# A change to a kernel

A Trainium2 kernel in raw Bass. Each change is traced through the code before it is run; then its result is given, and at the end why.

## The inputs

From the reference program:

~~~python
D_MODEL = 1024
BATCH = 1
SEQ = 1024
DEPTH = 1
MIX_WIDTH = D_MODEL
PLE_DIM = 256
DA_WIDTH = MIX_WIDTH // 2
DA_HEADS = 4
DA_V_DIM = DA_WIDTH // DA_HEADS
DA_HEAD_DIM = DA_V_DIM // 2
ROT_DIM = DA_HEAD_DIM // 4
ROPE_THETA = 500000.0
Q_BLOCK = 128
HG_WIDTH = MIX_WIDTH - DA_WIDTH
HG_HEADS = 4
HG_KEY_DIM = HG_WIDTH // HG_HEADS
HG_VAL_DIM = HG_WIDTH // HG_HEADS
CHUNK = 64
D_FF = 2816
CONV_WIDTH = 3
EPS = 1e-6
IN_SPLIT_SIZES = (
    DA_HEADS * 2 * DA_HEAD_DIM,
    DA_HEADS * 2 * DA_HEAD_DIM,
    DA_HEADS * DA_V_DIM,
    HG_HEADS * HG_KEY_DIM,
    HG_HEADS * HG_KEY_DIM,
    HG_HEADS * HG_KEY_DIM,
    HG_HEADS * HG_VAL_DIM,
    HG_HEADS * HG_VAL_DIM,
)
IN_COLS = sum(IN_SPLIT_SIZES)
IN_SPLIT_POINTS = tuple(int(c) for c in np.cumsum(IN_SPLIT_SIZES)[:-1])
HEAD_DIM = 64
CONV_HEADS = 4
ATTN_HEADS = 8
SGU_HEADS = 4
CONV_W = CONV_HEADS * HEAD_DIM
ATTN_W = ATTN_HEADS * HEAD_DIM
SGU_W = SGU_HEADS * HEAD_DIM
D_MIX = CONV_W + ATTN_W + SGU_W
def setup_inputs(seed=0):
    out = dict(first_inputs(seed))
    for name, value in second_inputs(seed + 1).items():
        if name != "x":
            out[name + "_2"] = value
    return out
def setup_inputs(seed=0):
    import zlib
    import numpy as np
    out = dict(_drawn_inputs(seed))
    spreads = {}
    factors = {'lam_q1': 64.0,
     'hg_lb_gamma': 3.104,
     'ffn_conv_b': 5.149,
     'norm_ple_g': 6.537,
     'q_norm_g_2': 5.144,
     'k_norm_g_2': 7.132,
     'sgu_norm_g_2': 6.376,
     'sgu_b_2': 4.696,
     'norm3_g_2': 36.358}
    for name, (base, spread) in spreads.items():
        noise = np.random.default_rng([zlib.crc32(name.encode()), seed]).standard_normal(out[name].shape)
        drawn = base * np.exp(spread * noise) if base else spread * noise
        out[name] = jnp.asarray(drawn.astype(out[name].dtype))
    for name, factor in factors.items():
        out[name] = (out[name] * factor).astype(out[name].dtype)
    return out
~~~

## The kernel

This version passes the check below. Parts that the changes do not touch are left out, as marked.

~~~python
import itertools
from contextlib import ExitStack
import numpy as np
import concourse.bass as bass
from concourse import mybir
F32 = mybir.dt.float32
F32R = mybir.dt.float32r
I32 = mybir.dt.int32
ALU = mybir.AluOpType
ACT = mybir.ActivationFunctionType
AX_X = mybir.AxisListType.X
P = 128
T = 1024
# ... lines 14 to 19 left out
HEADS = 4
# ... lines 21 to 42 left out
U_DA = 0
U_HG = U_DA + 3 * HEADS
U_OUT = U_HG + 5 * HEADS
# ... lines 46 to 66 left out
SPREAD = tuple(range(N_DA, N_HG + HEADS - 1))
# ... lines 68 to 91 left out
class Plan:
    def __init__(self, turn, n_pairs, depths, prior, orders):
# ... lines 94 to 108 left out
        self.index = {kind: n for n, kind in enumerate(self.kinds)}
        self.depth_of = {m: jj for ms in self.groups for jj, m in enumerate(ms)}
        self.group_of = {m: g for g, ms in enumerate(self.groups) for m in ms}
        self.slot = [[o for first, o in orders if n >= first][-1][n % 4] for n in range(self.entries)]
        self.before = [max([m for m in range(n) if self.slot[m] == self.slot[n]], default=None)
                       for n in range(self.entries)]
# ... lines 115 to 120 left out
        for g, ms in enumerate(self.groups):
# ... lines 122 to 152 left out
        for ms in self.groups:
            for jj, m in enumerate(ms):
# ... lines 155 to 198 left out
def da_fill(h):
    return (U_DA + 3 * h + 4, 3) if h + 1 < HEADS else (U_HG + 1, 2)
# ... lines 201 to 210 left out
def hg_fill(h):
    return (U_HG + 5 * (h + 1), 3)
def hg_slots(h):
    steps = filling(*hg_fill(h), 1)[0]
    counts = (5, 6, 3, 3, 2, 3, 2, 4, 2, 1, 2, 1, 2, 3, 2, 2, 2, 3)
    slots = [[steps.pop(0) for _ in range(n)] for n in counts]
    return slots
def out_fill():
    steps = filling(U_OUT, KT, 1, HEADS, 0, 51)[0]
    counts = (2, 5, 4, 3, 3, 3, 3, 3, 3, 3, 3, 3, 2, 3, 2, 2, 2, 2)
    return [[steps.pop(0) for _ in range(n)] for n in counts]
def out_bank(j, hf):
    return 6 + hf if j % 2 and j < 6 else hf
def out_tail():
    return [filling(U_OUT, KT, 1, HEADS, a, b)[0] for a, b in ((51, 55), (55, 60), (60, 64))]
def sb_fill(p):
    return (U_SB + 3 * (p + 1), 3)
def sb_slots(p):
    n = 2 * NSEG + 2
    if p + 1 == HEADS:
        return filling(*sb_fill(p), n)
    steps = filling(*sb_fill(p), 1)[0]
    counts = [3] * 8 + [2] * 4 + [1] * 4 + [2] * 2 + [1] * 8
    return [[steps.pop(0) for _ in range(m)] for m in counts]
S_SUM = 13
def bass_two_blocks(nc, io):
    ctx = ExitStack()
    with ctx:
        def at(name, cols, off, dt=F32, parts=P):
            shape = [parts, *cols] if isinstance(cols, tuple) else [parts, cols]
            return nc.alloc_sbuf_tensor_at(name, shape, dt, offset=SBUF_BASE + off)
        def sem(name):
            return ctx.enter_context(nc.semaphore(name))
        KB = 1024
        a_hi = at("a_hi", (KT, T), 0, F32R)
        a_lo = at("a_lo", (KT, T), 32 * KB, F32R)
        b_hi = at("b_hi", (KT, T), 64 * KB, F32R)
        b_lo = at("b_lo", (KT, T), 96 * KB, F32R)
        x = at("x", (KT, T), 128 * KB)
        mix = at("mix", (KT, T), 128 * KB)
        w_raw = at("w_raw", (2, T), 160 * KB)
        w_hi = at("w_hi", (2, T), 168 * KB, F32R)
        w_lo = at("w_lo", (2, T), 176 * KB, F32R)
        rstd = at("rstd", T, 184 * KB)
        TMP = 188 * KB
        pad_a = at("pad_a", (2, 1032), TMP)
        sq = at("sq", (2, 1032), TMP)
        c_buf = at("c_buf", T, TMP + 8256)
        ss = at("ss", T, TMP + 8256 + 4096)
        CST = TMP + 8256 + 8192
        ident = at("ident", P, CST)
        cst = at("cst", 104, CST + 512)
        vec = at("vec", NVEC, CST + 928)
        VEC_END = CST + 928 + (4 * NVEC + 31) // 32 * 32
        der = at("der", NDER, VEC_END)
        SM_END = VEC_END + (4 * NDER + 31) // 32 * 32
        rows = at("rows", (2, 16), SM_END)
        dsum = at("dsum", (2, 2, KT), SM_END + 128)
        rsm = at("rsm", P, SM_END + 256)
        guard = at("guard", P, SM_END + 256 + 512)
        one = cst[:, 0:1]
        invf = cst[:, 4:5]
        lower_rows, upper_rows = cst[:, 72:104], cst[:, 56:88]
# ... lines 274 to 280 stand in the diff
        mg_hi = [at(f"mg_hi{k}", T, S0 + o * KB, F32R) for k, o in enumerate((8, 12, 36, 52))]
        mg_lo = [at(f"mg_lo{k}", T, S0 + o * KB, F32R) for k, o in enumerate((4, 32, 48, 24))]
        dq = [at("dq_even", (2, T), S0), at("dq_odd", (2, T), 144 * KB)]
        dqs = [[at(f"dqs{m}_even", T, (152 + 4 * m) * KB, F32R) for m in range(2)],
               [at(f"dqs{m}_odd", T, TMP + 8256 + 4096 * m, F32R) for m in range(2)]]
        dkk = [[at(f"dkk{m}_even", T, S0 + (53 + 4 * m) * KB, F32R) for m in range(2)],
               [at(f"dkk{m}_odd", T, TMP + 4096 * m, F32R) for m in range(2)]]
        dkl = [at("dkl_even", T, S0 + 4 * KB, F32R), at("dkl_odd", T, 148 * KB, F32R)]
        dqz = [at("dqz0", T, S0 + 28 * KB, F32R), at("dqz1", T, S0 + 36 * KB, F32R)]
        dv = at("dv", T, S0 + 8 * KB)
        dvt = at("dvt", (KT, P), S0 + 12 * KB)
        de0 = at("de0", (2, T), S0 + 16 * KB)
        de1 = at("de1", T, S0 + 24 * KB)
        dwt = at("dwt", (2, HALF), S0 + 32 * KB)
        cosm = at("cosm", T, S0 + 40 * KB)
        sinm = at("sinm", T, S0 + 44 * KB)
        ang = at("ang", T, S0 + 49 * KB)
        ang2 = at("ang2", (2, 64), S0 + 53 * KB)
        ang0 = at("ang0", 64, S0 + 53 * KB + 512)
        third_hi = at("third_hi", T, S0 + 24 * KB, F32R)
        third_lo = at("third_lo", T, S0 + 32 * KB, F32R)
        other_q = dvt[:, :, :].rearrange("p c e -> p (c e)")
        posi = at("posi", 64, S0 + 57 * KB, mybir.dt.int32)
        turns_ = at("turns_", (3, 64), S0 + 58 * KB)
        turn_ = [turns_[:, n, :] for n in range(3)]
        hq = [at("hq_even", T, S0), at("hq_odd", T, TMP)]
        hz = [[at("hzf_even", T, S0 + 4 * KB), at("hzb_even", T, S0 + 8 * KB)],
              [at("hzf_odd", T, TMP + 4 * KB), at("hzb_odd", T, TMP + 8256 + 4096)]]
        hv = at("hv", T, S0 + 12 * KB)
        hg = at("hg", T, S0 + 16 * KB)
        hvt = at("hvt", (KT, P), S0 + 20 * KB)
        hk = at("hk", (2, T), S0 + 24 * KB)
        hf_ = at("hf", (2, T), S0 + 32 * KB)
        hqd = at("hqd", (2, T), S0 + 40 * KB)
        hdec = at("hdec", 2 * (T - 8), S0 + 48 * KB)
        hatt = at("hatt", T, S0 + 56 * KB)
        hkd = at("hkd", (KT, P), S0 + 60 * KB)
        hkd_flat = hkd[:, :, :].rearrange("p c e -> p (c e)")
        hmask = at("hmask", (LEVELS, P), TMP + 8256, I32)
        def decays(l):
            if l == 0:
                return hf_, 0
            return hdec, 2 * (T - (T >> (l - 1)))
        def strided(tile, first, *dims):
            whole = tile[:, :, :] if len(tile.shape) == 3 else tile[:, :]
            return bass.AP(tensor=whole.tensor, offset=first, ap=[whole.ap[0], *dims])
        def diagonal(tile, r):
            return tile[:, :].rearrange("p (c t) -> p c t", t=P)[:, :, 32 * r:32 * r + 32]
        def halves(tile, l, first, n):
            hs = 1 << l
            return strided(tile, first, [2 * hs, n // (2 * hs)], [T + hs, 2], [1, hs])
        sk = [at("sk_even", (2, T), S0), at("sk_odd", (2, T), 128 * KB)]
        sv = at("sv", T, S0 + 8 * KB)
        svt = at("svt", (KT, P), S0 + 12 * KB)
        sb = at("sb", (4, HALF), S0 + 16 * KB)
        sa = at("sa", (4, HALF), S0 + 24 * KB)
        srem = at("srem", (2, T + 8), S0 + 32 * KB)
        sw = at("sw", (4, HALF), S0 + 41 * KB)
        swt = at("swt", (4, HALF), S0 + 49 * KB)
        hsm = at("hsm", T // 4, S0 + 57 * KB)
# ... lines 341 to 351 left out
        p_raw = [at(f"p_raw{k}", T, S0 + o * KB) for k, o in enumerate((32, 56))]
        e_hi = at("e_hi", (PT, T), S0 + 40 * KB, F32R)
        e_lo_ = [at(f"e_lo_{k}", T, S0 + o * KB, F32R) for k, o in enumerate((32, 56))]
# ... lines 355 to 359 left out
        class Operands:
            def __init__(self, name, places, squares, ring_at, stage_at, raw_at, sum_at):
                self.comb = [[at(f"{name}_comb{n}{j}", (4, HALF), pl[n] * KB, F32R) for n in range(2)]
                             for j, pl in enumerate(places)]
                self.stage = [at(f"{name}_stage{j}", (4, HALF), pl[1] * KB) for j, pl in enumerate(places)]
                self.lower = [[at(f"{name}_lower{n}{j}", T, pl[2 + n] * KB, F32R) for n in range(2)]
                              for j, pl in enumerate(places)]
                self.first = [[at(f"{name}_first{n}{j}", HALF, pl[4 + n] * KB, F32R) for n in range(2)]
                              for j, pl in enumerate(places)]
                self.square = [at(f"{name}_square{t}", T, squares[t] * KB) for t in range(2)]
                self.ring = [[at(f"{name}_ring{n}{r}", (3, HALF), o[n] * KB, F32R) for n in range(2)]
                             for r, o in enumerate(ring_at)]
                self.wait_ = [at(f"{name}_wait{r}", (3, HALF), o * KB) for r, o in enumerate(stage_at)]
                self.raw = [quarter] + [[at(f"{name}_raw{jj}{i}", HALF, o * KB)[:, :] for i, o in enumerate(os)]
                                        for jj, os in enumerate(raw_at)]
                self.sums = [asum, chunk] + [at(f"{name}_sum{jj}", HALF, o * KB) for jj, o in enumerate(sum_at)]
# ... lines 376 to 397 left out
        def last_first(of):
            if of is of1:
# ... lines 400 to 415 left out
        def banks(a, n=2):
            return ps[:, a:a + n, :].rearrange("p a b -> p (a b)")
        gate_row, conv, upper = banks(5), banks(5), ps[:, 7, :]
# ... lines 419 to 422 left out
        factors = nc.dram_tensor("factors", (len(SPREAD), KT, P), F32, kind="Internal").ap()
# ... lines 424 to 428 left out
        w_split = sem("w_split")
# ... lines 430 to 445 left out
        fac_in = sem("fac_in")
# ... lines 447 to 487 left out
        decayed = sem("decayed")
# ... lines 489 to 539 left out
        f_hi = sem("f_hi")
        f_lo = sem("f_lo")
# ... lines 542 to 550 left out
        sv_ready = sem("sv_ready")
        qk2_ready = sem("qk2_ready")
        g_sq = sem("g_sq")
        g_done = sem("g_done")
        qk_high = sem("qk_high")
        a_free = sem("a_free")
        qk_low = sem("qk_low")
        e_mm = sem("e_mm")
        e_out = sem("e_out")
        block = ctx.enter_context(nc.Block())
        @block.sync
        def _(sp_):
            for k in range(KT):
                sp_.dma_start(x[:, k, :], io["x"][:, k, :]).then_inc(x_in[k], 16)
                if k < 2:
                    sp_.dma_start(w_raw[:, k, :], io["w_mix"][k]).then_inc(w_in[k], 16)
                elif k == 2:
                    sp_.dma_start(ident[:, :], io["ident"]).then_inc(param_in, 16)
            def load_mix(u):
                sp_.wait_ge(w_split, u - 1)
                sp_.dma_start(w_raw[:, u % 2, :], io["w_mix"][u]).then_inc(w_in[u % 2], 16)
            for u in range(2, 5):
                load_mix(u)
            for n, order in enumerate((2, 0, 1)):
                sp_.wait_ge(cs_ready, n + 1)
                sp_.dma_start(rope[order].rearrange("f (b t) -> (f b) t", t=64), turn_[order][:, :]
                              ).then_inc(cs_out, 16)
            sp_.wait_ge(cs_clear, 3)
            sp_.wait_ge(cs_out, 48)
            for n, m, r in ((2, sinm, 0), (0, sinm, 8), (2, sinm, 64), (0, sinm, 72), (1, cosm, 0),
                            (1, cosm, 8), (1, cosm, 64), (1, cosm, 72)):
                sp_.dma_start(m[r:r + 8, :], rope[n]).then_inc(cs_in, 16)
            sp_.wait_ge(acc_free, half_no(U_DA, 1))
            for r in (0, 64):
                sp_.dma_start(ang[r:r + 8, :], dq[0][r + 8:r + 16, 1, :]).then_inc(swapped, 16)
                sp_.dma_start(ang[r + 8:r + 16, :], dq[0][r:r + 8, 1, :]).then_inc(swapped, 16)
            def swap_rows(h, i):
                t = 1 - i
                sp_.wait_ge(acc_free, half_no(U_DA + 3 * h + i, 1))
                if i:
                    sp_.wait_ge(qk_ready, 2 * h + 1)
                elif h > 1:
                    sp_.wait_ge(st_sum, N_DA + h - 1)
                else:
                    sp_.wait_ge(qk_ready, 2)
                for r in (0, 64):
                    sp_.dma_start(ang[r:r + 8, :], dq[h % 2][r + 8:r + 16, t, :]).then_inc(swap_dma, 16)
                    sp_.dma_start(ang[r + 8:r + 16, :], dq[h % 2][r:r + 8, t, :]).then_inc(swap_dma, 16)
            def pad_queries(h):
                sp_.wait_ge(qk_high, 4 * h + 4)
                sp_.wait_ge(scored, 2 * KT * h)
                for m in range(2):
                    r = slice(64 * m, 64 * m + 64)
                    sp_.dma_start(dqz[m][r, :].bitcast(F32), dqs[h % 2][m][r, :].bitcast(F32)).then_inc(z_in, 16)
            def spread_factors(n):
                i = SPREAD.index(n)
                sp_.wait_ge(st_inv, n + 1)
                sp_.dma_start(factors[i], rsm[0:P:16, :]).then_inc(fac_out, 16)
                sp_.wait_ge(fac_out, 16 * (i + 1))
# ... lines 610 to 616 stand in the diff
                load_mix(u)
            for h in range(1, HEADS):
                swap_rows(h, 0)
                load_mix(U_DA + 3 * h + 4)
                if h > 1:
                    spread_factors(N_DA + h - 2)
                swap_rows(h, 1)
                load_mix(U_DA + 3 * h + 5)
                pad_queries(h)
                load_mix(U_DA + 3 * h + 6)
            spread_factors(N_DA + HEADS - 2)
            def weights(name, u0, n, cols=(T, T), first=0, skip=0):
                src = io[name]
                def load(i, s, u):
                    sp_.wait_ge(w_split, u - 1)
                    sp_.dma_start(w_raw[:, s, 0:cols[s]],
                                  src[bass.ds(2 * i + s + skip, 1), :, 0:cols[s]].rearrange("u p n -> (u p) n")
                                  ).then_inc(w_in[s], 16)
                with sp_.Fori(first, n // 2, 1) as i:
                    for s in range(2):
                        load(i, s, u0 + 2 * i + s)
            def load_quarter(ff, name, q, i):
                if q == 0 and i % 2 and ff.turn == 0:
                    sp_.wait_ge(w_split, U_OUT)
                elif q == 0:
                    sp_.wait_ge(w_split, (U_PLE, U_PLE2)[ff.turn] - 1 + i // 2)
                elif i == 0:
                    sp_.wait_ge(s_ready, ff.sum_no["pair", q - 1, E_S2])
                elif i == 1:
                    sp_.wait_ge(s_ready, ff.sum_no["pair", q - 1, E_S4])
                    if q == 1:
                        sp_.wait_ge(e_lo, ff.entry(0, E_A12) + 1)
                elif i == 2:
                    sp_.wait_ge(e_lo, ff.entry(q - 1, E_S3) + 1)
                else:
                    sp_.wait_ge(e_lo, ff.entry(q - 1, E_A22) + 1)
                    sp_.wait_ge(s_ready, ff.sum_no["pair", q - 1, E_S1])
                sp_.dma_start(quarter[i], io[name][2 * q + i // 2, :, i % 2 * HALF:(i % 2 + 1) * HALF]
                              ).then_inc(quarter_in[i], 16)
            for u in range(U_HG + 4, U_OUT):
                if u > U_HG + 5 and (u - U_HG) % 5 == 1:
                    spread_factors(N_HG + (u - U_HG) // 5 - 2)
                load_mix(u)
            for k in range(2 * KT):
                u = U_OUT + k
                sp_.wait_ge(w_split, u - 1)
                sp_.dma_start(w_raw[:, u % 2, 0:HALF], io["w_out"][k]).then_inc(w_in[u % 2], 16)
                if k == 0:
                    spread_factors(N_HG + HEADS - 2)
                if k == 1:
                    sp_.wait_ge(acc_full, half_no(U_OUT - 1, 1))
                if 1 <= k <= KT:
                    sp_.dma_start(xpart[k - 1][:, :], io["x"][:, KORD[k - 1], :]).then_inc(x_in[k - 1], 16)
                if k == 4:
                    load_quarter(FF1, "w_gu", 0, 3)
                    load_quarter(FF1, "w_gu", 0, 1)
            def load_down(ff, of, name, m, i):
                g, jj = ff.group_of[m], ff.depth_of[m]
                q = ff.n_pairs - 1
# ... lines 676 to 735 left out
            def feed_forward_weights(ff, of, first, second, p_name, emb_name, u0):
# ... lines 737 to 762 left out
                for g, ms in enumerate(ff.groups):
                    for at_ in range(7):
                        load_block(ff, of, 7 * g + at_ + 4)
                        i = {0: 3, 2: 0, 3: 2, 5: 1}.get(at_)
                        if i is not None and g + 1 < len(ff.groups):
# ... lines 768 to 776 left out
            def spread_qk_factors(p):
# ... lines 778 to 781 left out
                for t in range(2):
                    for hh in range(2):
                        src = qk_factors[p - 1, :, 2 * t + hh, :].rearrange("(o r) c -> o r c", o=1)
                        sp_.dma_start(spread_qk[64 * hh:64 * hh + 64, t, :].rearrange("p (r c) -> p r c", r=4),
                                      src.to_broadcast([64, 4, T // 4])).then_inc(qk_fac_in, 16)
            for u in range(U_SB, U_OUT2):
# ... lines 788 to 790 left out
                sp_.wait_ge(w_split, u - 1)
# ... lines 792 to 799 left out
        def _(pool):
# ... lines 801 to 809 left out
            def split(u0, n, cols=(T, T)):
                def one_unit(u, s, turn, high_there, calm=None):
                    if not high_there:
# ... lines 813 to 816 left out
                        nc.gpsimd.tensor_tensor(w_hi[:, s, 0:cols[s]], w_raw[:, s, 0:cols[s]],
                                                zero.to_broadcast([P, cols[s]]), ALU.add).then_inc(w_hi_done, 1)
# ... lines 819 to 821 left out
                    nc.gpsimd.tensor_tensor(w_lo[:, s, 0:cols[s]], w_raw[:, s, 0:cols[s]],
                                            w_hi[:, s, 0:cols[s]].bitcast(F32), ALU.subtract).then_inc(w_split, 1)
                if u0 == 0:
                    for u in range(n, U_HG + 5):
# ... lines 826 to 830 left out
            def split_ahead(u):
# ... lines 832 to 834 left out
                nc.gpsimd.tensor_tensor(w_hi[:, s, :], w_raw[:, s, :], zero.to_broadcast([P, T]),
                                        ALU.add).then_inc(w_hi_done, 1)
                pool.wait_ge(w_hi_done, u + 1)
                nc.gpsimd.tensor_tensor(w_lo[:, s, :], w_raw[:, s, :], w_hi[:, s, :].bitcast(F32),
                                        ALU.subtract).then_inc(w_split, 1)
# ... lines 840 to 846 left out
            def lows_and_sums(ff, u0, cols, q):
                for u in range(u0, u0 + KT):
                    s = u % 2
                    pool.wait_ge(w_hi_done, u + 1)
                    nc.gpsimd.tensor_tensor(w_lo[:, s, 0:cols], w_raw[:, s, 0:cols],
                                            w_hi[:, s, 0:cols].bitcast(F32), ALU.subtract).then_inc(w_split, 1)
# ... lines 853 to 861 left out
            def feed_forward(ff, of, u0):
                tt = nc.gpsimd.tensor_tensor
                def unit_low(u):
                    pool.wait_ge(w_hi_done, u + 1)
                    tt(w_lo[:, u % 2, :], w_raw[:, u % 2, :], w_hi[:, u % 2, :].bitcast(F32),
                       ALU.subtract).then_inc(w_split, 1)
# ... lines 868 to 934 left out
                for ms in ff.groups:
                    for lows_of, sums_of in ((E_A22, E_S1), (E_A11, E_S3), (E_S1, E_S2), (E_A12, None),
# ... lines 937 to 939 left out
                        if sums_of is not None:
# ... lines 941 to 946 left out
            def first_low(u, hi, lo):
                pool.wait_ge(w_hi_done, u + 1)
                nc.gpsimd.tensor_tensor(lo, w_raw[:, u % 2, :], hi.bitcast(F32), ALU.subtract).then_inc(w_split, 1)
            pool.wait_ge(w_split, 1)
# ... lines 951 to 956 left out
            pool.wait_ge(w_split, U_OUT)
# ... lines 958 to 969 left out
        def _(pe):
            mm = nc.tensor.matmul
            def k_step(u, hf, k, s, hi, lo, nk, bank=None, free=None, at_=None):
                bank = hf if bank is None else bank
                n = k if at_ is None else at_
                if n == 0 and hf == 0:
                    pe.wait_ge(w_split, u + 1)
                if n == 0 and free is not None:
# ... lines 978 to 988 left out
            def gemm_half(u, hf, s, hi, lo, nk, wait_k=None, first=0, end=None):
                for k in range(first, nk if end is None else end):
# ... lines 991 to 996 left out
            def fill_out(slot):
                for u, hf, k in slot:
# ... lines 999 to 1004 left out
                    if k == 0:
                        if hf == 0:
                            pe.wait_ge(w_split, u + 1)
# ... lines 1008 to 1016 left out
            def gated_half(u, hf, k):
                if k == 0 and hf == 0:
                    pe.wait_ge(w_split, u + 1)
# ... lines 1020 to 1036 left out
            def head_sums(bank=7):
                for g, src in enumerate((c_buf, ss)):
# ... lines 1039 to 1042 left out
            def head_bcast(n):
                pe.wait_ge(st_inv, n + 1)
                for g, bank in enumerate((4, 2)):
                    for r in (0, 2, 1, 3):
                        rows_ = slice(64 * (r // 2), 64 * (r // 2) + 64)
                        for hh in range(2):
                            at_ = 32 * r + 16 * g + 8 * hh
                            last = mm(ps[64 * hh:64 * hh + 64, bank + r // 2, 256 * (r % 2):256 * (r % 2) + 256],
                                      ident[rows_, at_:at_ + 1].to_broadcast([64, 64]), hsm[rows_, :],
                                      start=True, stop=True)
                last.then_inc(st_bc, 1)
            def row_sums(*sources, first=0, more=False):
                for n, src in enumerate(sources):
                    ends = n + 1 == len(sources)
                    for half, ones in enumerate((lower_rows, upper_rows)):
# ... lines 1058 to 1071 left out
            def row_bcast(n, bank, src=rsm):
                pe.wait_ge(st_inv, n + 1)
                for c in (0, 4, 1, 5, 2, 6, 3, 7):
                    rows_ = slice(64 * (c // 4), 64 * (c // 4) + 64)
                    last = mm(ps[:, bank + c // 4, (c % 4) * P:(c % 4 + 1) * P],
                              ident[rows_, 16 * c:16 * c + 1].to_broadcast([64, P]), src[rows_, :],
# ... lines 1078 to 1111 left out
            def downward(ff, of, g, at_):
# ... lines 1113 to 1121 left out
                for jj, m in enumerate(ms):
# ... lines 1123 to 1208 left out
            def first_steps(u, k, free=None):
# ... lines 1210 to 1221 left out
                pe.wait_ge(w_split, u + 1)
# ... lines 1223 to 1249 left out
            pe.wait_ge(w_split, U_DA + 3)
# ... lines 1251 to 1258 left out
            mm(ps[:, 5, 0:2], one[0:64, :].to_broadcast([64, P]), der[0:64, DER["lamp"]:DER["lamp"] + 2],
# ... lines 1260 to 1335 left out
            for h in range(HEADS):
                u = U_HG + 5 * h
# ... lines 1338 to 1348 left out
                transposes(hv, 2, v_tr)
                pe.wait_ge(ksum_ready, h + 1)
                for r in range(4):
                    last = mm(ps[32 * r:32 * r + 32, 6, 0:2 * P], one.to_broadcast([P, 32]), diagonal(hatt, r),
# ... lines 1353 to 1426 left out
            def embedding(n, q0, h0, u0, turn):
                if not turn:
                    pe.wait_ge(e_out, KT + 6)
                for at_, k in enumerate(KFIN):
# ... lines 1431 to 1620 left out
        def _(dve):
# ... lines 1622 to 1638 left out
            def leave_half(u, hf, dst, bank=None):
                dve.wait_ge(acc_full, half_no(u, hf))
                tt(dst[:, hf * HALF:(hf + 1) * HALF], ps[:, hf if bank is None else bank, :], rstd[:, hf * HALF:(hf + 1) * HALF],
                   ALU.mult).then_inc(acc_free, 1)
            def evict(slot, u0, dsts):
                for u, hf in finished(slot):
                    leave_half(u, hf, dsts[u - u0])
# ... lines 1646 to 1667 left out
            def da_guard(h):
                if h:
                    dve.wait_ge(st_sum, N_DA + h)
                sums = dsum[:, h % 2, 0, :].rearrange("p (c o) -> p c o", o=1).to_broadcast([P, KT, 16])
# ... lines 1672 to 1679 left out
            def angles():
# ... lines 1681 to 1684 left out
                for n, off in enumerate((0.0, 0.25)):
# ... lines 1686 to 1689 left out
                both = a.rearrange("p (o t) -> p o t", o=1).to_broadcast([P, 2, 64])
# ... lines 1691 to 1726 left out
            tt(w_lo[:, 0, :], w_raw[:, 0, :], w_hi[:, 0, :].bitcast(F32), ALU.subtract).then_inc(w_split, 1)
# ... lines 1728 to 1741 left out
            def row_max(h, qt, m):
                g = KT * h + qt
                dve.wait_ge(scored, 2 * g + m + 1)
                step(nc.vector.reduce_max(rows[:, m, 0:1], banks(2 + 2 * m), AX_X))
# ... lines 1746 to 1784 left out
            def da_norm(h):
                dve.wait_ge(fac_in, 16 * (h + 1))
                stt(mix[:, h, :], mix[:, h, :], dcol("subln"), spread[:, :], ALU.mult,
                    ALU.mult).then_inc(mix_ready, 1)
            turn_first(1)
            turn_first(0)
            leave_half(U_DA + 2, 0, dv[:, :], 4)
            dve.wait_ge(dve_step, steps[0])
            rotate_first(1)
            rotate_first(0)
            for t in (1, 0):
                for m in range(2):
                    low(0, t, m)
            leave_half(U_DA + 2, 1, dv[:, :], 7)
            bounds()
            leave(U_DA + 3, dq[1][:, 1, :])
            for h in range(HEADS):
                u_next = da_fill(h)[0]
                slots = da_slots(h)
                if h + 1 < HEADS:
                    next_ = [dq[(h + 1) % 2][:, 0, :], dv[:, :], dq[h % 2][:, 1, :] if h + 2 < HEADS else hq[0][:, :]]
                else:
                    next_ = [hz[0][0][:, :], hz[0][1][:, :]]
                for qt in range(KT):
                    if qt:
                        combine(h, qt - 1)
                    row_max(h, qt, 0)
                    row_max(h, qt, 1)
                    if qt == 2 and h:
                        da_root(h - 1)
                    if qt == 3 and h:
                        da_norm(h - 1)
                    if qt == 0 and h:
                        da_inverse(h - 1)
                    if qt:
                        evict(sum(slots[3 * qt - 3:3 * qt], []), u_next, next_)
                    if h + 1 < HEADS:
                        if qt == 1:
                            rotate(h + 1, 1, 0)
                            rotate(h + 1, 1, 1)
                        elif qt == 2:
                            rotate(h + 1, 1, 2)
                        elif qt == 4:
                            for part in range(3):
                                rotate(h + 1, 0, part)
                        elif qt == 5:
                            low(h + 1, 1, 0)
                        elif qt == 6:
                            low(h + 1, 1, 1)
                combine(h, KT - 1)
                da_guard(h)
                evict(sum(slots[3 * KT - 3:3 * KT], []), u_next, next_)
                if h + 1 < HEADS:
                    low(h + 1, 0, 0)
                    low(h + 1, 0, 1)
                evict(sum(slots[3 * KT:], []), u_next, next_)
            def chunks(buf, size):
                return buf.rearrange("p (n t) -> p n t", t=size)
            def hg_norm(h, bank=None):
                if bank is None:
                    dve.wait_ge(fac_in, 16 * (HEADS + h + 1))
# ... lines 1846 to 1852 stand in the diff
                dve.wait_ge(f_hi, F_MIX + k + 1)
                tt(lo[:, :], mix[:, k, :], hi[:, :].bitcast(F32), ALU.subtract).then_inc(f_lo, 1)
            def add_part(slot):
                for u, hf in finished(slot, HEADS):
                    k, c = u - U_OUT, slice(hf * HALF, (hf + 1) * HALF)
                    dve.wait_ge(acc_full, half_no(u, hf))
                    dve.wait_ge(x_in[k], 32)
                    tt(xpart[k][:, c], ps[:, out_bank(k, hf), :], xpart[k][:, c], ALU.add).then_inc(acc_free, 1)
            def weights_low(u):
                dve.wait_ge(w_hi_done, u + 1)
                tt(w_lo[:, u % 2, :], w_raw[:, u % 2, :], w_hi[:, u % 2, :].bitcast(F32),
                   ALU.subtract).then_inc(w_split, 1)
            for h in range(HEADS):
                u = U_HG + 5 * h
                hqh, hzh = hq[h % 2], hz[h % 2]
                o = (h + 1) % 2
                next_ = [hq[o][:, :], hz[o][0][:, :], hz[o][1][:, :]]
                u_next = hg_fill(h)[0]
                slots = hg_slots(h) if h + 1 < HEADS else out_fill()
                def leaves(slot):
                    if h + 1 < HEADS:
                        evict(slot, u_next, next_)
                    else:
                        add_part(slot)
                def decay_pairs(l):
                    src, first = decays(l)
                    dst, to = decays(l + 1)
                    n = T >> (l + 1)
                    step(tt(strided(dst, to, [n, 2], [1, n]), strided(src, first, [2 * n, 2], [2, n]),
                            strided(src, first + 1, [2 * n, 2], [2, n]), ALU.mult))
                if h == 2:
                    for k in range(2):
                        mix_low(k, ma_lo[k], ma_hi[k])
                elif h == 3:
                    mix_low(2, ma_lo[2], ma_hi[2])
                for d in range(2):
                    j = HEADS * d + h
                    dve.wait_ge(sig_done, 4 * h + 2 * d + 2)
                    step(ts(hf_[:, d, :], hf_[:, d, :], dcol("omlb", j), dcol("lb", j), ALU.mult, ALU.add))
                    step(ts(hk[:, d, :], hk[:, d, :], dcol("omlb", j), None, ALU.mult))
# ... lines 1893 to 1900 stand in the diff
                    da_inverse(HEADS - 1)
                    da_root(HEADS - 1)
# ... lines 1903 to 1908 stand in the diff
                if h == 0:
                    da_norm(HEADS - 1)
# ... lines 1911 to 1922 stand in the diff
                    b = slice(32 * r, 32 * r + 32)
                    on = ident[b, b].bitcast(I32).rearrange("p (o t) -> p o t", o=1).to_broadcast([32, KT, 32])
                    ins = nc.vector.copy_predicated(chunks(hatt[b, :], P)[:, :, b], on,
                                                    ps[b, 6, 0:2 * P].rearrange("p (n t) -> p n t", t=32))
                ins.then_inc(att_put, 1)
                dve.wait_ge(q_first, h + 1)
                def decay(l, g):
                    hs, n = 1 << l, HALF >> (l + 1)
                    src, first = decays(l)
                    nb = T >> l
                    at_ = first + g * (nb // 2)
                    k_, q_ = halves(hk, l, g * HALF, HALF), halves(hqd, l, g * HALF, HALF)
                    tt(k_, k_, strided(src, at_ + 1, [2, n], [nb - 1, 2], [0, hs]),
                       ALU.mult).then_inc(k_decayed, 1)
                    tt(q_, q_, strided(src, at_ + nb + 1, [2, n], [-nb - 1, 2], [0, hs]),
                       ALU.mult).then_inc(decayed, 1)
                def put(l, g):
                    i = 15 * h + 1 + 2 * l + g
                    dve.wait_ge(att_put, i - 1 if l or g else i)
                    mask = hmask[:, l, :].rearrange("p (o t) -> p o t", o=1).to_broadcast([P, 4, P])
                    out = hatt[:, g * HALF:(g + 1) * HALF].rearrange("p (c t) -> p c t", t=P)
                    data = ps[:, (4, 2)[l % 2] + g, :].rearrange("p (c t) -> p c t", t=P)
                    nc.vector.copy_predicated(out, mask, data).then_inc(att_put, 1)
                dve.wait_ge(hmask_in, 16)
                for l in range(LEVELS):
                    if l:
                        decay_pairs(l)
                    for g in range(2):
                        i = 2 * l + g
                        dve.wait_ge(lvl_mm, 15 * h + 2 + i)
                        if l:
                            dve.wait_ge(decayed, 14 * h + i - 1)
                        decay(l, g)
                        if i == 2 * LEVELS - 1:
                            leaves(slots[i - 2])
                        put(l, g)
                        if h + 1 == HEADS and i in (4, 8):
# ... lines 1960 to 1966 stand in the diff
                    weights_low(u + 8)
                for d in range(2):
                    n = 2 * h + d
                    dve.wait_ge(kv_mm, n + 1)
                    far, first = decays(LEVELS)
                    order = range(KT) if d == 0 else range(KT - 1, -1, -1)
                    order = list(order)
                    for a, c in zip(order[:-1], order[1:]):
                        kv = ps[:, 4 + a // 4, (a % 4) * P:(a % 4 + 1) * P]
                        dst = hk[:, d, c * P:(c + 1) * P]
                        if a == order[0]:
                            ins = nc.vector.tensor_copy(dst, kv)
                        else:
                            ins = stt(dst, hk[:, d, a * P:(a + 1) * P],
                                      far[:, first + KT * d + a:first + KT * d + a + 1], kv, ALU.mult, ALU.add)
                        if c == order[-1]:
                            ins.then_inc(state_ready, 1)
                        else:
                            step(ins)
                    if d == 0:
                        leaves(slots[2 * LEVELS + 1] + slots[2 * LEVELS + 2])
                leaves(slots[2 * LEVELS + 3])
                if h + 1 < HEADS:
                    weights_low(u + 9)
            tail = out_tail()
            add_part(tail[0])
            row_inverse(N_HG + HEADS - 1, 1.0 / P)
            add_part(tail[1])
            hg_norm(HEADS - 1, 4)
            add_part(tail[2])
            mix_low(KT - 1, mg_lo[3], mg_hi[3])
            def rest(k):
                dve.wait_ge(f_hi, F_MIX2 + k + 1)
                tt(b_lo[:, k, :], mix[:, k, :], b_hi[:, k, :].bitcast(F32), ALU.subtract).then_inc(f_lo, 1)
            def add_to_x(u, k, old=None, bank=0):
                for hf in range(2):
                    c = slice(hf * HALF, (hf + 1) * HALF)
                    dve.wait_ge(acc_full, half_no(u, hf))
                    tt(x[:, k, c], ps[:, bank + hf, :], x[:, k, c] if old is None else old[:, c],
                       ALU.add).then_inc(acc_free, 1)
            def staged(of, jj, gain, part=0):
                k, k4 = jj, jj + KPAIR
                gk, g4 = col(gain, k), col(gain, k4)
                a, b = x[:, k, :], x[:, k4, :]
                t1, t2, t3, t4 = (of.stage[jj][:, COMB[t], :] for t in ("T1", "T2", "T3", "T4"))
                if jj == KPAIR - 1:
                    scaled, t1 = last_first(of)
                    t0 = STAGES * (of is of2) + jj
                    if part < 2:
                        step(ts(scaled, a[:, HALF:T], gk, None, ALU.mult))
                        stt(t1, a[:, 0:HALF], gk, scaled, ALU.mult, ALU.subtract).then_inc(t_stage, 1)
                    if part == 1:
                        return
                    dve.wait_ge(t_stage, t0 + 1)
                    stt(t2, b[:, HALF:T], g4, t1, ALU.mult, ALU.add).then_inc(t_stage, 1)
                    stt(t3, b[:, HALF:T], g4, scaled, ALU.mult, ALU.subtract).then_inc(t_stage, 1)
                    dve.wait_ge(t_stage, t0 + 3)
                    stt(t4, b[:, 0:HALF], g4, t2, ALU.mult, ALU.subtract).then_inc(t_stage, 1)
                    return
                step(ts(t3, a[:, HALF:T], gk, None, ALU.mult))
# ... lines 2027 to 2122 left out
            def downs(ff, of, h, gain):
# ... lines 2124 to 2127 left out
                def add_up(n):
                    if ff.turn == 0 or n < KT - 2:
                        add_square((Q_PLE, Q_3)[ff.turn], n, banks((5, 2)[ff.turn]), [sq[:, r, 0:T] for r in range(2)],
# ... lines 2131 to 2347 left out
            leave_half(U_SB + 2, 0, sv[:, :], 4)
            head_inverse(N_QK)
            dve.wait_ge(st_bc, bc_no(N_QK))
            for t, gain in enumerate((dcol("qn"), col("kn"))):
                stt(sk[0][:, t, :], sk[0][:, t, :], gain, banks(4 - 2 * t), ALU.mult, ALU.mult).then_inc(qk2_ready, 1)
            leave_half(U_SB + 2, 1, sv[:, :])
            dve.wait_ge(x_out, 16 * KT)
            for p in range(HEADS):
# ... lines 2356 to 2361 left out
                for n in range(NSEG + 1):
# ... lines 2363 to 2372 left out
                    if p + 1 < HEADS and n == NSEG - 1:
                        dve.wait_ge(qk_fac_in, 64 * (p + 1))
                        for t, gain in enumerate((dcol("qn"), col("kn"))):
# ... lines 2376 to 2386 left out
            def gate_bias(j):
                dve.wait_ge(gs_mm, j + 1)
                tt(chunks(mix[:, 6 + j, :], P), banks(4 + 2 * j).rearrange("p (n t) -> p n t", t=P),
                   gb[:, j, :].rearrange("p (o t) -> p o t", o=1).to_broadcast([P, KT, P]),
# ... lines 2391 to 2402 left out
            leave_half(U_CV1 + 1, 0, cc[:, 1, :])
            dve.wait_ge(gate_in, 48)
            tt(gw[:, :, :], gw[:, :, :], gmask[:, :].rearrange("p (o t) -> p o t", o=1)
               .to_broadcast([P, 4, P]), ALU.mult).then_inc(gw_ready, 1)
            dve.wait_ge(st_bc, bc_no(N_SG))
            for j in range(2):
                stt(gv[:, j, :], gv[:, j, :], col("sgu_g", j), banks(4 - 2 * j), ALU.mult,
                    ALU.mult).then_inc(gn_ready, 1)
            leave_half(U_CV1 + 1, 1, cc[:, 1, :])
# ... lines 2412 to 2420 left out
            leave_half(U_SU + 1, 0, gu[:, 1, :])
            for k in range(2, KT - 1):
                rest(k)
            leave_half(U_SU + 1, 1, gu[:, 1, :])
# ... lines 2425 to 2460 left out
        def _(act):
# ... lines 2462 to 2486 left out
            def keep_rstd(n, bank=5):
                act.wait_ge(st_bc, bc_no(n))
                av(rstd[:, :], banks(bank), ACT.Copy).then_inc(rstd_ready, 1)
# ... lines 2490 to 2545 left out
            def exps(h, qt, m):
# ... lines 2547 to 2552 left out
                av(de1[:, :] if m else de0[:, g % 2, :], banks(2 + 2 * m), ACT.Exp, scale=0.125,
# ... lines 2554 to 2575 left out
            def value_rows(h):
# ... lines 2577 to 2579 left out
                av(dvt[:, :, :], banks(4).rearrange("p (c e) -> p c e", c=KT), ACT.Copy).then_inc(v_ready, 1)
# ... lines 2581 to 2624 left out
            for h in range(HEADS):
                u = U_HG + 5 * h
# ... lines 2627 to 2636 left out
                av(hvt[:, :, :], banks(2).rearrange("p (c e) -> p c e", c=KT), ACT.Copy).then_inc(v_ready, 1)
# ... lines 2638 to 2653 left out
                for d in range(2):
# ... lines 2655 to 2657 left out
                    av(hkd[:, d:KT - 1 + d, :], banks(2).rearrange("p (c e) -> p c e", c=KT)[:, d:KT - 1 + d, :],
# ... lines 2659 to 2669 left out
                av(mix[:, HEADS + h, :], banks(6), ACT.Copy).then_inc(ho_out, 1)
# ... lines 2671 to 2698 left out
            def output_weights_high(u, cols):
                act.wait_ge(w_split, u)
# ... lines 2701 to 2703 left out
            def combined_high(of, which, jj):
# ... lines 2705 to 2708 left out
                for n, name in enumerate(("T1", "T2", "T3", "T4")):
# ... lines 2710 to 2720 left out
            def entry_high(ff, of, e):
# ... lines 2722 to 2726 left out
                if before is not None:
# ... lines 2728 to 2735 left out
                else:
                    jj = ff.depth_of[q] if what == "down" else 0
                    part = {E_A11: 0, E_A12: 1, E_A22: 3}.get(i)
                    if part is not None:
# ... lines 2740 to 2788 left out
            def feed_forward(ff, of, n_stat, first_part, second_part):
# ... lines 2790 to 2831 left out
                for g, ms in enumerate(ff.groups):
                    for at_, i in enumerate(DORD):
# ... lines 2834 to 2969 left out
            for p in range(HEADS):
                if p == 0:
# ... lines 2972 to 2974 left out
                    av(rstd_f[:, :], banks(2), ACT.Copy).then_inc(xf_ready, 1)
                    head_sqrt(N_QK)
                    act.wait_ge(x_out, 16 * KT)
                for n in range(NSEG + 2):
# ... lines 2979 to 2983 left out
                    if n == 0:
                        act.wait_ge(sv_tr, p + 1)
                        av(svt[:, :, :], banks(6).rearrange("p (c e) -> p c e", c=KT),
# ... lines 2987 to 3012 left out
            for j in range(2):
                act.wait_ge(g_tr, j + 1)
                av(gvt[:, j, :, :], banks(6 - 4 * j).rearrange("p (c e) -> p c e", c=KT),
# ... lines 3016 to 3051 left out
            for n, c in enumerate(pieces):
# ... lines 3053 to 3081 left out
def kernel(**inputs):
# ... lines 3083 to 3085 left out
    def tiles(w, order=None):
        kt, nt = w.shape[0] // P, w.shape[1] // P
        w = w.reshape(kt, P, nt, P).transpose(2, 1, 0, 3).reshape(nt, P, kt * P)
        return w if order is None else w[order]
# ... lines 3090 to 3112 left out
    for j, name in enumerate(("lam_q1", "lam_k1", "lam_q2", "lam_k2")):
# ... lines 3114 to 3149 left out
~~~

## The check

Each version is built for the chip and then run in the instruction-level simulator with its race detector on. The run must end, and the outputs must be finite and agree with the reference within bounds. A version can fail by a data race, a semaphore race, a deadlock, NaN or inf, wrong values, a read of memory that it has not written, or a refusal by the build. The simulator fills memory that was never written with NaN and refuses most reads of bytes that still belong to an earlier tile.

## Change 1, to the kernel above

~~~diff
--- before.py
+++ after.py
@@ -274,7 +274,7 @@
         heads = (cst[:, 24:56], cst[:, 8:40])
         S0 = 64 * KB
         spread = at("spread", T, -15 * KB)
-        spread_g = at("spread_g", T, (64 + 48) * KB)
+        spread_g = [at(f"spread_g{k}", T, o * KB) for k, o in enumerate((-7, -7, 64 + 48))]
         xpart = [at(f"part{k}", T, (16 + 4 * k if k < 4 else 32 + 4 * k) * KB) for k in range(KT)]
         ma_hi = [at(f"ma_hi{k}", T, o * KB, F32R) for k, o in enumerate((-15, -11, -7, 64))]
         ma_lo = [at(f"ma_lo{k}", T, (128 + 4 * k) * KB, F32R) for k in range(HEADS)]
@@ -610,7 +610,7 @@
                 sp_.wait_ge(mix_ready, i)
                 if i >= HEADS:
                     sp_.wait_ge(decayed, 14 * (i - HEADS + 1))
-                sp_.dma_start((spread_g if i >= HEADS else spread)[:, :], factors[i].rearrange("(o c) t -> o (c t)", o=1).to_broadcast([P, T])
+                sp_.dma_start((spread_g[i - HEADS] if i >= HEADS else spread)[:, :], factors[i].rearrange("(o c) t -> o (c t)", o=1).to_broadcast([P, T])
                               ).then_inc(fac_in, 16)
             sp_.wait_ge(swap_dma, 64)
             for u in range(5, 7):
@@ -1846,7 +1846,7 @@
                 else:
                     dve.wait_ge(st_bc, bc_no(N_HG + h))
                 step(stt(mix[:, HEADS + h, :], mix[:, HEADS + h, :], col("hgn"),
-                         spread_g[:, :] if bank is None else banks(bank), ALU.mult, ALU.mult))
+                         spread_g[h][:, :] if bank is None else banks(bank), ALU.mult, ALU.mult))
                 dve.wait_ge(silu_done, h + 1)
                 tt(mix[:, HEADS + h, :], mix[:, HEADS + h, :], hg[:, :], ALU.mult).then_inc(mix_ready, 1)
             def mix_low(k, lo, hi):
@@ -1893,8 +1893,9 @@
                     if h:
                         dve.wait_ge(ho_mm, h)
                     ins = tt(hqd[:, 1 - d, :], hqh[:, :], hf_[:, d, :], ALU.mult)
+                    if d == 0:
+                        leave_half(u + 3, 0, hv[:, :])
                 ins.then_inc(q_first, 1)
-                leave_half(u + 3, 0, hv[:, :])
                 step(tt(hatt[:, :], hk[:, 0, :], hk[:, 1, :], ALU.add))
                 tt(hatt[:, :], hatt[:, :], hqh[:, :], ALU.mult).then_inc(ksum_ready, 1)
                 if h == 0:
@@ -1903,6 +1904,10 @@
                 else:
                     row_inverse(N_HG + h - 1, 1.0 / P)
                 leave_half(u + 3, 1, hv[:, :])
+                if h + 1 < HEADS:
+                    decay_pairs(0)
+                    if h:
+                        weights_low(u + 5)
                 if h + 1 == HEADS:
                     mix_low(3, ma_lo[3], ma_hi[3])
                     mix_low(4, mg_lo[0], mg_hi[0])
@@ -1911,12 +1916,12 @@
                 else:
                     hg_norm(h - 1)
                     dve.wait_ge(mix_ready, HEADS + h)
-                if h + 1 < HEADS:
-                    if h == 0:
-                        dve.wait_ge(w_split, U_HG + 5)
+                if h == 0:
+                    dve.wait_ge(w_split, U_HG + 5)
                     weights_low(u + 5)
                 leave_half(u + 4, 0, hg[:, :])
-                decay_pairs(0)
+                if h + 1 == HEADS:
+                    decay_pairs(0)
                 leave_half(u + 4, 1, hg[:, :])
                 dve.wait_ge(lvl_mm, 15 * h + 1)
                 for r in range(4):
@@ -1960,7 +1965,7 @@
                             mix_low(4 + i // 4, mg_lo[i // 4], mg_hi[i // 4])
                         if i and i != 2 * LEVELS - 2:
                             leaves(slots[i - 1])
-                        if h + 1 < HEADS and i in (2, 8):
+                        if h + 1 < HEADS and i in (1, 8):
                             weights_low(u + 6 + i // 6)
                 leaves(slots[2 * LEVELS - 1] + slots[2 * LEVELS])
                 if h + 1 < HEADS:
~~~

### Trace

1. The hunks, in order.
 - `spread_g` becomes three views of 4 KiB, at -7, -7 and 112 KB.
 - The `factors[i]` DMA writes `spread_g[i - HEADS]`.
 - `hg_norm(h)` reads `spread_g[h]`.
 - `leave_half(u + 3, 0, hv)` moves between the d=0 and d=1 passes, ahead of `q_first`.
 - For h=0..2, `decay_pairs(0)` moves ahead of the norm. For h=1,2, `weights_low(u + 5)` moves too.
 - The old weights place serves only h=0, and the old decay place only h=3.
 - `weights_low(u + 6)` moves from i=2 to i=1.

2. Does the index stay inside three views? `SPREAD = tuple(range(N_DA, N_HG + HEADS - 1))`. The call with `N_HG - 1` finishes the DA entries, so indices 0..3 are DA and 4..6 are HG. `i - HEADS` is 0, 1, 2. `hg_norm` uses a spread for h=0,1,2; the h=3 call passes bank 4, so the conditional never evaluates `spread_g[3]`. Each view has its own DMA write before its read, through `fac_in >= 16 * (HEADS + h + 1)`: 80, 96, 112.

3. Can the second DMA into -7 KB overwrite factors still being read? Index 5 waits `mix_ready >= 5`. The fifth increment comes from the second multiply of `hg_norm(0)`, which follows the `step(stt(...))` that reads `spread_g[0]`. The read is finished, so the reuse is ordered.

4. What else lies at -7..-3 KB? `spread` is -15..-11 and `ma_hi[1]` is -11..-7, both clear. `ma_hi[2]` is exactly -7..-3. DVE calls `mix_low(2, ma_lo[2], ma_hi[2])` at the start of h=3. `hg_norm(1)`, the last reader of the low view, is in h=2. `hg_norm(2)` runs in h=3 and its factors are at 112 KB, away from `ma_hi[2]`. The ScalarE write of `ma_hi[2]` is in left-out lines. Its order after `hg_norm(1)` is not printed, and this remains the open point.

5. Does `decay_pairs(0)` destroy factors? `decays(1)` gives `hdec` at element 0. The output is 2 x 512 fp32, 4096 bytes at 112..116 KB, exactly the old `spread_g`. For h=1,2 the factors are now at -7 KB, so the early write misses them. For h=3 the factors are at 112 KB and `decay_pairs(0)` still follows `hg_norm(2)`. For h=0 only `spread` is read by `da_norm(3)`. No overwrite.

6. Can the index 6 DMA hit live decays of head 2? It waits `decayed >= 14 * 3 = 42`. Seven levels times two halves give 14 a head, so 42 means that all of head 2's query decays are done. `decay_pairs(1)`, which reads elements 0..1023, precedes the last of them. The `far` values of head 2 start at 2 * (1024 - 16) = 2016, byte 8064, past the 4096 bytes written. Indices 4 and 5 no longer touch `hdec`, so early decays of heads 1 and 2 do not meet a DMA.

7. Are the inputs of the early `decay_pairs(0)` ready? It reads `hf_`, both directions, written by `step(ts(hf_...))` in the d loop. Both passes are over, and each write is wrapped in `step`, which carries the same-engine order. The output is first read by `decay_pairs(1)` and `decay(1, g)`, after the `step` around the write. In head 0 the bytes 112..116 KB overlap `ang` (113..117 KB), used by the head 3 rotation on DVE; the move passes only `da_norm(3)`, which uses `mix` and `spread`. No printed wait is skipped that protected `ang`.

8. The hoisted `leave_half(u + 3, 0, hv)`: `ins` is not reassigned, so `q_first` is still on the d=1 multiply of `hqd`. The d=1 work now waits for `acc_full` of unit u+3 half 0. Could that be circular? PE needs `w_split >= u + 4`, which the preceding head supplies through `weights_low(u + 8)`, and for h=0 through the pool. Whether PE would wait `q_first` before this unit is in left-out lines, but the printed use of `q_first` belongs to the levels, after the transposes of `hv`, and those need u+3 itself. On bytes, `hv` at head 0 overlays `dvt`; `acc_full` comes from a later matmul, and the Trainium skill's TensorE page says that matmuls complete in program order, so the older PE reads are over. For later heads the old transposes likewise precede this unit on PE. `acc_free` increments keep their order (u+3 half 0, half 1, u+4 half 0, half 1).

9. Early `weights_low(u + 5)` in h=1,2 writes `w_lo` slot (u+5) % 2, the slot of unit u+3. Is PE done reading it? `leave_half(u + 3, 1, hv)` stands just before and waits for the final half of u+3. Closed. It also waits `w_hi_done >= u + 6`. For h=1, unit U_HG+10 is loaded before SP reaches `spread_factors(N_HG)` at U_HG+11, so the load does not depend on the norm. ScalarE's place for that high half is left out; no printed line ties it to `hg_norm`.

10. `weights_low(u + 6)` at i=1: `u + 6 + 1 // 6` is u+6, and i=8 gives u+7, so each unit is split once. The slot is that of u+4, whose second half was left by `leave_half(u + 4, 1, hg)`. For h=1 its load follows `spread_factors(N_HG)`, needing `st_inv`, `mix_ready >= 4` and `decayed >= 14`, all earlier than this place. In h=0 the existing wait `w_split >= U_HG + 5` still precedes `weights_low(u + 5)`, so the pool's increments and DVE's stay ordered.

11. Sum: the new operands are SBUF fp32 of 128 by 1024, legal for DMA and VectorE, and no allocation lies outside the range already used by `ma_hi[2]`. The riskiest access is the sharing of -7 KB between `spread_g[1]` and `ma_hi[2]`. The move of view 2 to 112 KB, together with `mix_low(2)` standing in h=3, separates the stages on the printed side. The ScalarE waits carry the remaining uncertainty, with a race or a cyclic wait as the alternatives. The forecast is a pass.

Verdict before the run: it passes the check (chance of passing: 77 in 100).

### Result

The version passed the check.

## Why change 1 passed

A near version failed with a data race:

~~~text
RaceCondition: Single-core race (core 0)
WRITE(spread_g2_74) without proper synchronization with prior op READ(ma_hi3_86) which is DVE instruction #647, but this WRITE is only synchronized with DVE instructions through #644. The current op is SDMA packets on HWDGE queue of SP (qSPDynamicHW) engines 0,1,2,3,4,5,6,7,8,9,10,11,12,13,14,15 (#100 on engine 0).
Prior Instruction I-19889 : DVE TensorTensor wait:S[f_hi]>=4 out=[dt.float32r@ma_lo3_90_set:[[1024, 128], [1, 1024]]] in=[dt.float32@mix_54_set+3072:[[8192, 128], [1, 1024]], dt.float32@ma_hi3_86_set:[[1024, 128], [1, 1024]]] op=AluOpType.subtract  update:S[f_lo]++1
[cut]
~~~

From that version to this one:

~~~diff
--- before.py
+++ after.py
@@ -275,5 +275,5 @@
         S0 = 64 * KB
         spread = at("spread", T, -15 * KB)
-        spread_g = [at(f"spread_g{k}", T, o * KB) for k, o in enumerate((-7, -7, 64))]
+        spread_g = [at(f"spread_g{k}", T, o * KB) for k, o in enumerate((-7, -7, 64 + 48))]
         xpart = [at(f"part{k}", T, (16 + 4 * k if k < 4 else 32 + 4 * k) * KB) for k in range(KT)]
         ma_hi = [at(f"ma_hi{k}", T, o * KB, F32R) for k, o in enumerate((-15, -11, -7, 64))]
@@ -1905,7 +1905,8 @@
                     row_inverse(N_HG + h - 1, 1.0 / P)
                 leave_half(u + 3, 1, hv[:, :])
-                decay_pairs(0)
-                if 0 < h < HEADS - 1:
-                    weights_low(u + 5)
+                if h + 1 < HEADS:
+                    decay_pairs(0)
+                    if h:
+                        weights_low(u + 5)
                 if h + 1 == HEADS:
                     mix_low(3, ma_lo[3], ma_hi[3])
@@ -1920,4 +1921,6 @@
                     weights_low(u + 5)
                 leave_half(u + 4, 0, hg[:, :])
+                if h + 1 == HEADS:
+                    decay_pairs(0)
                 leave_half(u + 4, 1, hg[:, :])
                 dve.wait_ge(lvl_mm, 15 * h + 1)
~~~

The tight place is where the third factor tile lives while head 3 starts. In `spread_factors`, index 6 waits for `mix_ready` 6, `decayed` 42 and its inverse, plus `fac_out`. None follows `mix_low(3, ma_lo[3], ma_hi[3])`, which DVE issues after `row_inverse` in head 3.

The near version put `spread_g[2]` at 64 KB, exactly where `ma_hi[3]` lies. Its message names that pair: the DMA write of `spread_g2` against DVE #647, a read of `ma_hi3` with `wait:S[f_hi]>=4`, while the DMA is ordered only through #644.

Here `(-7, -7, 64 + 48)` keeps view 2 at 112 KB, away from `ma_hi[3]`. Those 4096 bytes are the start of `hdec`. The wait for `decayed` 42 covers head 2's reads of them, and in head 3 `decay_pairs(0)` stays under `if h + 1 == HEADS:`, after `hg_norm(2)`. Heads 1 and 2 may decay early because their factors are at -7 KB. Index 5 waits for `mix_ready` 5, which `hg_norm(0)` raises after reading view 0.

The deciding rule comes from the message: a DMA write needs a wait covering the earlier DVE read of the same bytes. Returning view 2 to 112 KB while leaving the near version's early `decay_pairs(0)` in head 3 would likely have clashed with the factors (not run).

On a chip. No chip run of this version is shown, and a pass in the simulator leaves that open.

The trace in hindsight. Steps 5 and 6 decided it: view 2 against `hdec`, with `decayed` 42 and the late decay in head 3.

Step 7 is false in "the move passes only `da_norm(3)`": in head 0 it also passes the wait for `w_split`, `weights_low(u + 5)` and `leave_half(u + 4, 0, hg[:, :])`. Step 11 is false in "no allocation lies outside the range already used by `ma_hi[2]`": view 2 is at 112 to 116 KB, that range is -7 to -3 KB. Its "move of view 2 to 112 KB" is false too, since 112 KB is the old place.

Steps 4, 8 and 9 rested on left-out ScalarE and PE lines, and step 7 on the left-out rotation. The pass settles these doubts for the simulator only.

To carry over. When a DMA-filled tile is split into views at new addresses, list for each view every tile on those bytes, and check that the waits of that view's own DMA cover the last reader there and that the next writer follows the view's read.
